# A change to a kernel

A Trainium2 kernel in raw Bass. Each change is traced through the code before it is run; then its result is given, and at the end why.

## The inputs

From the reference program:

~~~python
D_MODEL = 1024
BATCH = 1
SEQ = 256
DEPTH = 2
N_BRANCH = 4
BRANCH_W = 512
NORM_EPS = 1e-6
LRU_HEADS = 8
LRU_HD = BRANCH_W // LRU_HEADS
CONV_W = 4
LRU_C = 8.0
S5_GROUP = 16
S5_GROUPS = BRANCH_W // S5_GROUP
S5_STATE = 64
RET_HEADS = 4
RET_HD = BRANCH_W // RET_HEADS
RET_CHUNK = 128
RET_ROPE_BASE = 10000.0
NSA_HEADS = 8
NSA_KV_HEADS = 2
NSA_HD = BRANCH_W // NSA_HEADS
NSA_GQA = NSA_HEADS // NSA_KV_HEADS
CMP_LEN = 32
CMP_STRIDE = 16
CMP_HIDDEN = 256
SLC_BLOCK = 64
SLC_TOPK = 16
WIN = 512
Q_BLOCK = 128
ROPE_THETA = 500000.0
ROPE_DIM = NSA_HD // 4
FORCE_SCORE = 1e4
NEG = -1e30
NSA_KV_W = 6 * NSA_KV_HEADS * NSA_HD
IN_SIZES = (BRANCH_W, BRANCH_W, 3 * BRANCH_W, NSA_HEADS * NSA_HD, NSA_KV_W, 3 * NSA_HEADS,
            N_BRANCH * BRANCH_W, N_BRANCH * D_MODEL)
D_IN = sum(IN_SIZES)
kernel_name = 'hybrid_lru_s5_retention_nsa_block'
~~~

The reference program's inputs, by name, type and shape:

~~~text
x: float32 [1, 256, 1024]
norm_g: float32 [2, 1024]
w_in: float32 [2, 1024, 10008]
lru_conv_w: float32 [2, 4, 512]
lru_conv_b: float32 [2, 512]
lru_wa: float32 [2, 8, 64, 64]
lru_ba: float32 [2, 512]
lru_wx: float32 [2, 8, 64, 64]
lru_bx: float32 [2, 512]
lru_lambda: float32 [2, 512]
s5_lambda_re: float32 [2, 32, 64]
s5_lambda_im: float32 [2, 32, 64]
s5_b_re: float32 [2, 32, 64, 16]
s5_b_im: float32 [2, 32, 64, 16]
s5_c_re: float32 [2, 32, 16, 64]
s5_c_im: float32 [2, 32, 16, 64]
s5_log_dt: float32 [2, 32]
s5_d: float32 [2, 512]
s5_w_glu: float32 [2, 512, 1024]
s5_b_glu: float32 [2, 1024]
nsa_pos_k: float32 [2, 32, 64]
nsa_pos_v: float32 [2, 32, 64]
nsa_ck_w1: float32 [2, 2048, 256]
nsa_ck_w2: float32 [2, 256, 64]
nsa_cv_w1: float32 [2, 2048, 256]
nsa_cv_w2: float32 [2, 256, 64]
w_branch: float32 [2, 4, 512, 1024]
w_out: float32 [2, 1024, 1024]
final_norm_g: float32 [1024]
~~~

## The kernel

This version passes the check below. Parts that the changes do not touch are left out, as marked.

~~~python
import math
from contextlib import ExitStack
import numpy as np
import concourse.bass as bass
from concourse import mybir
P = 128
D = 1024
T = 256
TT = T // P
DEPTH = 2
BW = 512
KD = D // P
KB = BW // P
# ... lines 14 to 22 left out
CMP_W = 280
# ... lines 24 to 26 left out
CHUNKS = [("u_s5", 8, 512), ("cmp", 8, CMP_W), ("u_lru", 8, 512), ("ret_v", 8, 512), ("nsa_kv", 8, 512),
          ("ck", 16, 256), ("gate_s5", 8, 512), ("cv", 16, 256), ("gate_lru", 8, 512),
          ("merge_s5_0", 8, 512), ("merge_s5_1", 8, 512), ("ret_q", 8, 512), ("ret_k", 8, 512),
# ... lines 30 to 36 left out
CHUNK = {name: c for c, (name, _, _) in enumerate(CHUNKS)}
BRANCHES = ["s5", "lru", "ret", "nsa"]
UNITS, UNIT_END, UNIT_USED = [], [], []
for _c, (_name, _kt, _w) in enumerate(CHUNKS):
    if _name not in ("ck", "cv"):
        _k0 = 4 if _name[-1] == "b" and _name[:3] == "out" else 0
        UNITS += [(_c, k, 2, _w) for k in range(_k0, _k0 + _kt, 2)]
    UNIT_END.append(len(UNITS))
NU = len(UNITS)
for _u in range(NU):
    UNIT_USED.append((UNIT_USED[-1] if _u else 0) + (_u + 1 != UNIT_END[UNITS[_u][0]]))
# ... lines 48 to 53 stand in the diff
PI2_A = 6.28125
PI2_B = 0.0019350051879882812
PI2_C = TWO_PI - PI2_A - PI2_B
TURN = 6.2831845
ROUND = 12582912.0
# ... lines 59 to 100 left out
def hybrid_trunk(nc, a, out):
# ... lines 102 to 104 left out
    with ctx:
        def sb(name, shape, dt=f32):
            return ctx.enter_context(nc.sbuf_tensor(name, shape, dt))
        sems = []
        def sem(name):
            sems.append(ctx.enter_context(nc.semaphore(name)))
            return sems[-1]
        const = sb("const", [P, N_CONST])
        x = sb("x", [P, TT, D])
        raw = sb("raw", [P, N_RAW, 1024])
        w_hi = sb("w_hi", [P, N_SPLIT, 1024], f32r)
# ... lines 116 to 121 stand in the diff
        mt = sb("mt", [P, 2, TT, 512])
        gate = sb("gate", [P, 2, KB, T])
        rows = sb("rows", [P, P])
        rows2 = sb("rows2", [32, P])
        dt_in = sb("dt_in", [P, 2])
        vec = sb("vec", [P, V_ROWS])
# ... lines 128 to 136 left out
        u_lru = sb("u_lru", [P, KB, T + 3])
        ret_v = sb("ret_v", [P, TT, BW])
# ... lines 139 to 155 left out
        M = ctx.enter_context(nc.psum_tensor("M", [P, 4, 512], f32))
# ... lines 157 to 159 left out
        def S(i, n=1):
# ... lines 161 to 191 left out
        ro = u_lru[:, :, :].rearrange("p a b -> p (a b)")[:, 0:1024]
# ... lines 193 to 206 left out
        MF = M[:, :, :].rearrange("p b n -> p (b n)")
        g_row = kd[:, :, :, :, :, :].rearrange("p a y h u d -> p (a y h u d)")
        x_loaded, const_loaded = (ctx.enter_context(nc.semaphore(n)) for n in ("x_loaded", "const_loaded"))
        b_loaded, c_loaded, wl_loaded, cw1_loaded, cw_loaded = (sem(n) for n in (
            "b_loaded", "c_loaded", "wl_loaded", "cw1_loaded", "cw_loaded"))
        raw_loaded = [sem(f"raw_loaded{i}") for i in range(N_RAW)]
        hi_done, lo_done, unit_used = sem("hi_done"), sem("lo_done"), sem("unit_used")
        chunk_done = sem("chunk_done")
# ... lines 215 to 221 stand in the diff
        ang_ready, trig_done, bu_done, bu_used, h_done, y_done = (sem(n) for n in (
            "ang_ready", "trig_done", "bu_done", "bu_used", "h_done", "y_done"))
        y_used, s5_split = sem("y_used"), sem("s5_split")
        z_arg, z_tanh, z_ready, z_hi, z_lo = (sem(n) for n in ("z_arg", "z_tanh", "z_ready", "z_hi", "z_lo"))
        cmp_read, cmpT_done, blk_ready = (sem(n) for n in ("cmp_read", "cmpT_done", "blk_ready"))
        hid_tm_ready, hidT_done, hid_arg, hid_tanh, hid_ready = (sem(n) for n in (
            "hid_tm_ready", "hidT_done", "hid_arg", "hid_tanh", "hid_ready"))
        gate_tanh, mt_free = (sem(n) for n in ("gate_tanh", "mt_free"))
        yg_ready, yg_hi, yg_lo = (sem(n) for n in ("yg_ready", "yg_hi", "yg_lo"))
        xc_ready, lru_mm, lru_act, lru_m2, lru_sqrt = (sem(n) for n in ("xc_ready", "lru_mm", "lru_act", "lru_m2", "lru_sqrt"))
        rope_ready, qkT_done, qkT_ready = sem("rope_ready"), sem("qkT_done"), sem("qkT_ready")
        rs_done, rs_ready, ro_done, rvar, rrstd, rn_ready, rnT_done, yr_ready = (sem(n) for n in (
            "rs_done", "rs_ready", "ro_done", "rvar", "rrstd", "rn_ready", "rnT_done", "yr_ready"))
        nrope_ready, nT_done, nT_ready = (sem(n) for n in (
            "nrope_ready", "nT_done", "nT_ready"))
        cw_done, kc_ready, vbd_ready, kcT_done, kcT_ready = (sem(n) for n in (
            "cw_done", "kc_ready", "vbd_ready", "kcT_done", "kcT_ready"))
        cs_done, cs_sub, cs_exp, cp_ready, cpT_done, cpT_ready, co_done, no_cmp = (sem(n) for n in (
            "cs_done", "cs_sub", "cs_exp", "cp_ready", "cpT_done", "cpT_ready", "co_done", "no_cmp"))
        at_even, at_s, at_max, at_exp, at_pT, at_pT_ready, at_o, at_no = (sem(n) for n in (
            "at_even", "at_s", "at_max", "at_exp", "at_pT", "at_pT_ready", "at_o", "at_no"))
        noT_done = sem("noT_done")
        mT_done, mhi_done, mlo_done = sem("mT_done"), sem("mhi_done"), sem("mlo_done")
        out_token, x_half = sem("out_token"), sem("x_half")
        STAGE = ("vectors_loaded", "raw_first", "dt_rows", "vecT", "vec_ready", "sq", "msq", "var", "rstd", "g_loaded")
        nxt = {n: sem("next_" + n) for n in STAGE}
        first = {n: ctx.enter_context(nc.semaphore("first_" + n)) for n in STAGE}
        normed, stored = (ctx.enter_context(nc.semaphore(n)) for n in ("normed", "stored"))
        raw_target = []
        _count = [0] * N_RAW
        for u, (c, _, _, _) in enumerate(UNITS):
            if u >= N_FIRST:
                _count[u % N_RAW] += 32 if c == CHUNK["cmp"] else 16
            raw_target.append(_count[u % N_RAW])
        def ch(name):
            return CHUNK[name] + 1
        def wait_unit_read(eng, u):
            c = UNITS[u][0]
            if u + 1 == UNIT_END[c]:
                eng.wait_ge(chunk_done, c + 1)
            else:
                eng.wait_ge(unit_used, UNIT_USED[u])
# ... lines 264 to 271 left out
        def flat(t):
            return t.rearrange("p a b -> p (a b)")
        def gated_features(name):
            return {"s5": flat(gate[:, 0]), "lru": flat(gate[:, 1]), "ret": flat(qT[:, :, :]), "nsa": MF[:, 1024:2048]}[name]
        def bc(ap, shape):
            return ap.to_broadcast(shape)
        def load_unit(sp, u, l, signal):
            c, k, n, w = UNITS[u]
            name = CHUNKS[c][0]
            dst = raw[:, u % N_RAW, 0:n * w].rearrange("p (k n) -> p k n", k=n)
            def load(d, src):
                sp.dma_start(d, src.rearrange("(k p) n -> p k n", p=P)).then_inc(signal, 16)
            def w_in(col, width, d=None):
                load(dst if d is None else d, a["w_in"][l][k * P:(k + n) * P, col:col + width])
            kind = name.split("_")[0]
            half = 512 * int(name[4] if kind == "out" else name[-1]) if kind in ("merge", "branch", "out") else 0
            if kind == "u":
                w_in(COL_S5 if name == "u_s5" else COL_LRU, w)
            elif kind == "ret":
                w_in(COL_RET + BW * "qkv".index(name[-1]), w)
            elif name == "nsa_q":
                w_in(COL_NQ, w)
            elif name == "nsa_kv":
                w_in(COL_KV, w)
            elif name == "cmp":
# ... lines 297 to 309 left out
        def load_vectors(sp, l, signal):
            def load(dst, src):
                sp.dma_start(dst, src).then_inc(signal, 16)
# ... lines 313 to 333 left out
        def keep_vectors(stage):
            nc.vector.tensor_copy(vec[:, :], M[:, 0, 0:V_ROWS])
            nc.vector.tensor_copy(flat(pos[:, :, :]), M[:, 0, P:P + 32]).then_inc(stage["vec_ready"], 1)
# ... lines 337 to 345 left out
        def inverse_root(gp, stage):
            gp.wait_ge(stage["var"], 1)
            nc.gpsimd.tensor_tensor(st[:, 2:4], st[:, 0:2], m_half[:, 0:2], ALU.pow).then_inc(stage["rstd"], 1)
        with nc.Block() as block:
            @block.sync
            def _(sp):
                sp.dma_start(x[:, :, :], a["x"][0].rearrange("(t p) d -> p t d", p=P)).then_inc(x_loaded, 16)
                sp.wait_ge(first["dt_rows"], 1)
                sp.dma_start(const[:, :], a["constants"]).then_inc(const_loaded, 16)
                load_vectors(sp, 0, first["vectors_loaded"])
                for u in range(N_FIRST):
                    load_unit(sp, u, 0, first["raw_first"])
                sp.wait_ge(first["raw_first"], RAW_ALL)
            @block.gpsimd
            def _(gp):
                gp.memset(half_pi[:, :], math.pi / 2)
                gp.memset(m_half[:, :], -0.5)
                gp.memset(wa[:], 0.0)
                gp.memset(wx[:], 0.0)
                gp.memset(rows[:], 0.0).then_inc(first["dt_rows"], 1)
                gp.wait_ge(first["dt_rows"], 1)
                inverse_root(gp, first)
# ... lines 368 to 385 left out
        with nc.Fori(0, DEPTH) as l:
            with nc.Block() as block:
                @block.sync
                def _(sp):
                    def load_cw1(name):
                        for n in range(4):
                            sp.dma_start(cw1(n).rearrange("p (k n) -> p k n", k=4),
                                         a[f"nsa_{name}_w1"][l][512 * n:512 * n + 512, :].rearrange("(k p) n -> p k n", p=P)
                                         ).then_inc(cw1_loaded, 16)
                    for u in range(N_FIRST, N_RAW):
                        load_unit(sp, u, l, raw_loaded[u])
                    for f, name in enumerate(("s5_b_re", "s5_b_im")):
                        sp.dma_start(b_nat[:, f], a[name][l].rearrange("(s g) n c -> (g n) s c", g=2)).then_inc(b_loaded, 16)
                    for f, name in enumerate(("s5_c_re", "s5_c_im")):
                        for g in range(2):
                            sp.dma_start(c_nat[:, f, :, g], a[name][l].rearrange("(q r) c n -> (r c) q n", q=KB)).then_inc(c_loaded, 16)
                    cw1_at = {UNIT_END[CHUNK["u_lru"]] + 3: "ck", UNIT_END[CHUNK["gate_s5"]] + 2: "cv"}
                    for u in range(N_RAW, NU):
                        if u in cw1_at:
                            name = cw1_at[u]
                            if name == "ck":
                                sp.wait_ge(xT_done, 4)
                            else:
                                sp.wait_ge(chunk_done, ch("ck"))
                            load_cw1(name)
                        if u == UNIT_END[CHUNK["nsa_kv"]]:
                            for tile, name in ((wa, "lru_wa"), (wx, "lru_wx")):
                                for g in range(2):
                                    sp.dma_start(tile[64 * g:64 * g + 64, :, 64 * g:64 * g + 64],
                                                 a[name][l].rearrange("(t g) i j -> g i t j", g=2)[g]).then_inc(wl_loaded, 16)
                            for m, name in enumerate(("nsa_ck_w2", "nsa_cv_w2")):
                                sp.dma_start(cw2[:, m], a[name][l].rearrange("(k p) d -> p k d", p=P)).then_inc(cw_loaded, 16)
                        if u == UNIT_END[CHUNK["merge_nsa_0"]]:
# ... lines 419 to 428 stand in the diff
                @block.gpsimd
# ... lines 430 to 443 stand in the diff
                    split_lo(NU)
                    inverse_root(gp, nxt)
                @block.scalar
                def _(act):
                    done = [0]
                    def run(out_, in_, func, signal=None, **kw):
                        i = nc.scalar.activation(out_, in_, func, **kw)
# ... lines 451 to 464 stand in the diff
                    cast_units(2)
                    act.wait_ge(lam_abs, 1)
                    run(S(1)[:, 0:4], S(0)[:, 0:4], ACT.Exp, lam_exp, scale=-1.0)
                    run(S(8), vec[:, V_DT:V_ROWS], ACT.Exp, dt_exp)
                    for k in range(KD):
                        if k % 2 == 0:
                            act.wait_ge(xT_done, k // 2 + 1)
# ... lines 472 to 477 stand in the diff
                    act.wait_ge(th_ready, 1)
                    run(S(13), S(12), ACT.Abs, th_sin)
                    act.wait_ge(th_sin, 1)
                    run(S(14), S(13), ACT.Sin, th_sin, bias=half_pi[:, 0:1], scale=-1.0)
                    run(S(15), S(12), ACT.Sin, th_sin)
                    cast_units(N_SPLIT)
                    def trig(p):
                        act.wait_ge(ang_ready, p + 1)
                        run(ang_s, ang_a, ACT.Abs, trig_done)
                        run(cos_sin[:, p % 2, 1], ang_a, ACT.Sin, trig_done, scale=TURN)
                        act.wait_ge(trig_done, 3 * p + 1)
                        run(cos_sin[:, p % 2, 0], ang_s, ACT.Sin, trig_done, scale=-TURN, bias=half_pi[:, 0:1])
                    next_cast("u_s5")
                    run(flat(u_s5[:, :, :]), pr("u_s5")[:, :], ACT.Copy)
                    run(flat(u_hi[:, :, :]), pr("u_s5")[:, :], ACT.Copy, evac("u_s5"))
                    act.wait_ge(bT_done, 1)
                    run(bT_hi[:, :, :, :].rearrange("p f q n -> p (f q n)"), MF[:, 1024:2048], ACT.Copy, bcT_ready)
                    act.wait_ge(cT_done, 1)
                    run(cT[:, :, :, :].rearrange("p f q n -> p (f q n)"), MF[:, 0:1024], ACT.Copy, bcT_ready)
                    cast_units(UNIT_END[CHUNK["u_s5"]] + N_SPLIT)
                    trig(0)
                    next_cast("cmp")
                    cm = pr("cmp")[:, :].rearrange("p (a n) -> p a n", a=TT)
                    run(cmp_tm, cm[:, :, 0:256], ACT.Copy, cmp_read)
                    run(bgate[:, :, :], cm[:, :, 256:CMP_W], ACT.Tanh, cmp_read, scale=0.5)
                    trig(1)
                    act.wait_ge(cmpT_done, 1)
                    for h in range(NKV):
                        for s in range(2):
                            run(x2[64 * s:64 * s + 64, :, h, :],
                                pr("cmp")[64 * h:64 * h + 64, 0:512].rearrange("p (m t s) -> p m t s", m=2, s=2)[:, :, :, s],
                                ACT.Copy, evac("cmp") if h and s else None)
                    next_cast("u_lru")
                    run(u_lru[:, :, 3:T + 3], pr("u_lru")[:, :].rearrange("p (t n) -> p t n", t=KB), ACT.Copy, evac("u_lru"))
                    trig(2)
                    next_cast("ret_v")
                    run(flat(ret_v[:, :, :]), pr("ret_v")[:, :], ACT.Copy, evac("ret_v"))
                    next_cast("nsa_kv")
                    kv = pr("nsa_kv")[:, :].rearrange("p (a y o h d) -> p a y o h d", a=TT, y=2, o=2, h=NKV)
                    for t in range(TT):
                        for dup in range(2):
                            run(kd[:, t, :, :, dup, :], kv[:, t, :, 0], ACT.Copy)
                        run(nv[:, t].rearrange("p (y h) d -> p y h d", y=2), kv[:, t, :, 1], ACT.Copy,
                            evac("nsa_kv") if t else None)
                    trig(3)
                    def hidden(m, name):
                        next_cast(name)
                        run(hid_tm[:, m, :], pr(name)[0:32, 0:256], ACT.Copy, hid_tm_ready)
                        act.wait_ge(hidT_done, m + 1)
                        run(hid_y[:, 64 * m:64 * m + 64], pr(name)[:, 512:576], ACT.Copy, evac(name))
                    hidden(0, "ck")
                    def gate_chunk(name):
# ... lines 530 to 533 left out
                        run(flat(gate[:, i % 2]), pr("gate_" + name)[:, :], ACT.Tanh, gate_tanh, scale=0.5)
                    def merge_chunk(name, half):
# ... lines 536 to 542 left out
                        run(flat(mt[:, half]), pr(full)[:, :], ACT.Tanh, evac(full), scale=0.5)
                    def hi_of_gated(name):
# ... lines 545 to 551 left out
                        run(flat(ys_hi[:, :, :]), gated_features(name), ACT.Copy, yg_hi)
# ... lines 553 to 612 left out
                    run(flat(nqT[:, :, :]), MF[:, 1024:2048], ACT.Copy, nT_ready)
                    run(flat(l_m), flat(l_m), ACT.Sqrt, lru_sqrt, scale=0.25)
# ... lines 615 to 619 left out
                    run(kcT[:, :], M[:, 1, 0:32], ACT.Copy, kcT_ready)
                    cast_units(UNIT_END[CHUNK["merge_lru_1"]])
                    act.wait_ge(rnT_done, 1)
                    run(flat(qT[:, :, :]), MF[:, 1024:2048], ACT.Copy, yr_ready)
# ... lines 624 to 627 left out
                    run(cmp_pT, M[:, 3, 0:256], ACT.Copy, cpT_ready)
                    def cast_room(name, read=0):
                        cast_units(min(NU, UNIT_END[CHUNK[name]] + read + N_SPLIT))
# ... lines 631 to 655 left out
                    for half in range(2):
                        act.wait_ge(mT_done, half + 1)
                        run(flat(h_hi[:, 4 * half:4 * half + 4, :]), MF[:, 1024 * half:1024 * half + 1024], ACT.Copy, mhi_done)
                        if not half:
                            cast_units(UNIT_END[CHUNK["branch_nsa_1"]] + N_SPLIT)
                    cast_units(NU)
# ... lines 662 to 666 left out
                def _(dve):
# ... lines 668 to 673 left out
                    v.memset(u_lru[:, :, 0:3], 0.0)
# ... lines 675 to 678 left out
                    lam, lam_i, lam_r = vec[:, V_LAM:V_LAM + 4], vec[:, V_LI:V_LI + 16], vec[:, V_LR:V_LR + 16]
                    v.scalar_tensor_tensor(S(0)[:, 0:4], lam, -1.0, lam, ALU.mult, ALU.max).then_inc(lam_abs, 1)
                    v.tensor_scalar(S(3)[:, 0:8], vec[:, V_BA:V_BA + 8], 0.5, None, ALU.mult)
                    v.tensor_scalar(S(5)[:, 0:4], vec[:, V_BGLU + 4:V_BGLU + 8], 0.5, None, ALU.mult)
                    v.tensor_scalar(S(11), lam_r, -1e-4, None, ALU.min)
                    dve.wait_ge(dt_exp, 1)
                    link(v.tensor_tensor(S(19), lam_i, S(8), ALU.mult))
                    v.tensor_tensor(S(9), S(11), S(8), ALU.mult).then_inc(mag_arg, 1)
                    link(v.tensor_scalar(S(18), S(19), 1.0 / TWO_PI, None, ALU.mult))
                    link(v.tensor_scalar(S(18), S(18), ROUND, ROUND, ALU.add, ALU.subtract))
                    for part in (PI2_A, PI2_B, PI2_C):
                        link(v.scalar_tensor_tensor(S(19), S(18), -part, S(19), ALU.mult, ALU.add))
                    v.tensor_scalar(S(12), S(19), 3.1415925, -3.1415925, ALU.min, ALU.max).then_inc(th_ready, 1)
                    for k in range(KD):
                        dve.wait_ge(hhi_done, k // 2 * 2 + 2)
                        v.scalar_tensor_tensor(h_lo[:, k, :], M[:, k // 2, (k % 2) * T:(k % 2 + 1) * T],
                                               vec[:, V_NORM + k:V_NORM + k + 1], h_hi[:, k, :].bitcast(f32),
                                               ALU.mult, ALU.subtract).then_inc(hlo_done, 1)
                    dve.wait_ge(th_ready, 1)
                    link(v.tensor_scalar(S(19), S(12), 1.0 / TWO_PI, None, ALU.mult))
                    link(v.tensor_scalar(S(16), S(19), 4096.0, ROUND, ALU.mult, ALU.add))
                    link(v.tensor_scalar(S(16), S(16), ROUND, 1.0 / 4096.0, ALU.subtract, ALU.mult))
                    link(v.tensor_tensor(S(17), S(19), S(16), ALU.subtract))
                    def angles(p):
                        if p:
# ... lines 704 to 711 left out
                        link(v.tensor_scalar(ang_s, ang_s, ROUND, ROUND, ALU.add, ALU.subtract))
                        link(v.tensor_tensor(ang_a, ang_a, ang_s, ALU.subtract))
# ... lines 714 to 723 left out
                    link(v.tensor_scalar(S(20), S(20), 1.0, None, ALU.subtract))
# ... lines 725 to 733 left out
                    link(v.tensor_tensor(S(25), S(25), S(27), ALU.subtract))
# ... lines 735 to 739 left out
                    for f, (b0, b1, op) in enumerate(((0, 1, ALU.subtract), (1, 0, ALU.add))):
# ... lines 741 to 753 left out
                    v.tensor_tensor(flat(u_lo[:, :, :]), flat(u_s5[:, :, :]), flat(u_hi[:, :, :]).bitcast(f32), ALU.subtract).then_inc(s5_split, 1)
                    dve.wait_ge(bcT_ready, 1)
                    v.tensor_tensor(bT_lo[:, :, :, :].rearrange("p f q n -> p (f q n)"), MF[:, 1024:2048],
                                    bT_hi[:, :, :, :].rearrange("p f q n -> p (f q n)").bitcast(f32), ALU.subtract).then_inc(s5_split, 1)
                    def scan_pair(p, between=()):
# ... lines 759 to 761 left out
                        re, im = M[:, 0:2, 0:T], M[:, 0:2, T:2 * T]
# ... lines 763 to 772 left out
                        link(v.tensor_tensor(t2, t2, t3, ALU.subtract))
# ... lines 774 to 788 left out
                        v.scalar_tensor_tensor(h_im, h_im, -1.0, t2, ALU.mult, ALU.subtract).then_inc(h_done, 1)
                    def s5_out(q):
                        dve.wait_ge(y_done, 2 * q + 2)
                        v.scalar_tensor_tensor(y_s5[:, q, :], u_s5[:, q, :], vec[:, V_D + q:V_D + q + 1],
                                               M[:, 2 + q % 2, 0:T], ALU.mult, ALU.add).then_inc(y_used, 1)
# ... lines 794 to 803 left out
                    def lo_of_gated(name):
                        i = BRANCHES.index(name)
                        dve.wait_ge(yg_hi, i + 1)
                        v.tensor_tensor(flat(ys_lo[:, :, :]), gated_features(name), flat(ys_hi[:, :, :]).bitcast(f32),
                                        ALU.subtract).then_inc(yg_lo, 1)
# ... lines 809 to 837 left out
                    dve.wait_ge(evac("cmp"), ev("cmp"))
# ... lines 839 to 903 left out
                    v.tensor_tensor(flat(ys_lo[:, :, :]), yf, flat(ys_hi[:, :, :]).bitcast(f32), ALU.subtract).then_inc(z_lo, 1)
                    dve.wait_ge(evac("u_lru"), ev("u_lru"))
# ... lines 906 to 930 left out
                    dve.wait_ge(evac("nsa_kv"), ev("nsa_kv"))
# ... lines 932 to 942 left out
                    v.scalar_tensor_tensor(flat(l_m), flat(l_r), 1.0, flat(l_m), ALU.add, ALU.mult).then_inc(lru_m2, 1)
# ... lines 944 to 948 left out
                    def decay_scores(h):
# ... lines 950 to 954 left out
                        v.tensor_tensor(ret_s[:, h % 2, T:T + P], M[:, h % 2, T:T + P], dec[:, 0:P], ALU.mult).then_inc(rs_ready, 1)
# ... lines 956 to 1010 left out
                    v.tensor_tensor(cs2, cs2, bc(st[:, 8:24].unsqueeze(2), [P, 16, 16]), ALU.subtract).then_inc(cs_sub, 1)
# ... lines 1012 to 1039 left out
                    def attention_out(i):
# ... lines 1041 to 1047 left out
                        src = M[:, 3, :].rearrange("p (a g d) -> p a g d", a=TT, g=4)
# ... lines 1049 to 1080 left out
                    for half in range(2):
# ... lines 1082 to 1084 left out
                        v.tensor_tensor(flat(h_lo[:, 4 * half:4 * half + 4, :]), MF[:, 1024 * half:1024 * half + 1024],
                                        flat(h_hi[:, 4 * half:4 * half + 4, :]).bitcast(f32), ALU.subtract).then_inc(mlo_done, 1)
# ... lines 1087 to 1099 left out
                def _(pe):
                    mm = nc.tensor.matmul
                    def tr(dst, src, rows_=P):
                        return nc.tensor.transpose(dst, src, ident[0:rows_, 0:rows_])
                    def split_product(dst, left, right, start, stop):
                        for n, (i, j) in enumerate(((0, 0), (0, 1), (1, 0))):
                            last = mm(dst, left[i], right[j], start=start and n == 0, stop=stop and n == 2, skip_group_check=True)
                        return last
                    def chunk(name, part=2):
                        c = CHUNK[name]
                        _, kt, w = CHUNKS[c]
                        u0 = UNIT_END[c - 1] if c else 0
                        n_units = UNIT_END[c] - u0
                        kind = name.split("_")[0]
                        todo = part if isinstance(part, range) else {
                            0: range(n_units // 2), 1: range(n_units // 2, n_units), 2: range(n_units)}[part]
                        ps = pr(name)
                        if c >= 2 and todo[0] == 0 and name not in ("out_0b", "out_1b"):
                            pe.wait_ge(evacuated[c % 2], c // 2)
# ... lines 1119 to 1126 stand in the diff
                                if name == "u_s5":
                                    pe.wait_ge(hlo_done, k + 1)
                                def wt(lo, hi):
# ... lines 1130 to 1136 stand in the diff
                                    for m in range(4):
                                        last = split_product(ps[:, m * T:(m + 1) * T], wt(m * P, (m + 1) * P), ht(0, T, (ys_hi, ys_lo)), st_ and m % 2 == 0, sp_)
                                else:
                                    pair = (ys_hi, ys_lo) if kind == "branch" else (h_hi, h_lo)
                                    for t in range(TT):
                                        last = split_product(ps[:, 512 * t:512 * t + w], ht(t * P, (t + 1) * P, pair), wt(0, w), st_, sp_)
# ... lines 1143 to 1146 left out
                    def compress(m, name):
# ... lines 1148 to 1152 left out
                        for k in range(16):
                            last = mm(pr(name)[0:32, 0:256], flat(nqT[:, :, :])[:, (16 * m + k) * 32:(16 * m + k + 1) * 32],
# ... lines 1155 to 1158 left out
                        for k in range(2):
                            last = tr(pr(name)[:, 512 + 32 * k:544 + 32 * k], hid_tm[:, m, k * P:(k + 1) * P], 32)
                        last.then_inc(hidT_done, 1)
                    def last_chunk():
                        u0 = UNIT_END[CHUNK["out_0b"]]
# ... lines 1164 to 1175 stand in the diff
                        if k % 4 == 0:
                            pe.wait_ge(x_norm, TT * (k // 4 + 1))
                        for t in range(TT):
                            last = tr(M[:, k // 2, (k % 2) * T + t * P:(k % 2) * T + (t + 1) * P], merged[:, t, k * P:(k + 1) * P])
                        if k % 2:
# ... lines 1181 to 1186 stand in the diff
                            last = tr(M[:, 2 + f, q * P:(q + 1) * P],
                                      b_exp[:, f, 4 * q:4 * q + 4].rearrange("p s g c -> p (s g c)"))
                    last.then_inc(bT_done, 1)
                    pe.wait_ge(c_ready, 2)
                    for f in range(2):
                        for q in range(KB):
                            last = tr(M[:, f, q * P:(q + 1) * P], c_nat[:, f, q].rearrange("p g n -> p (g n)"))
                    last.then_inc(cT_done, 1)
                    def state_inputs(p):
# ... lines 1196 to 1201 left out
                        for j in range(2):
                            r = slice(32 * (2 * (p % 2) + j), 32 * (2 * (p % 2) + j) + 32)
                            for f in range(2):
                                last = split_product(M[:, j, f * T:(f + 1) * T], (bT_hi[r, f, q, :], bT_lo[r, f, q, :]),
                                                     (u_hi[r, q, :], u_lo[r, q, :]), True, True)
                        last.then_inc(bu_done, 1)
                    def state_outputs(p):
# ... lines 1209 to 1212 left out
                        for j in range(2):
                            r = slice(32 * (2 * (p % 2) + j), 32 * (2 * (p % 2) + j) + 32)
                            dst = M[r, 2 + q % 2, 0:T]
                            for f in range(2):
                                last = mm(dst, cT[:, f, q, r], s5_h[:, p % 2, f, j, :], start=f == 0, stop=f == 1)
                        last.then_inc(y_done, 1)
                    chunk("cmp")
                    state_inputs(0)
                    chunk("u_lru", 0)
                    pe.wait_ge(cmp_read, 2)
                    for m in range(2):
                        for t in range(TT):
                            at = (2 * m + t) * P
                            last = tr(pr("cmp")[:, at:at + P], cmp_tm[:, t, m * P:(m + 1) * P])
                    last.then_inc(cmpT_done, 1)
                    chunk("u_lru", 1)
                    chunk("ret_v", 0)
                    state_inputs(1)
                    chunk("ret_v", 1)
                    state_outputs(0)
                    chunk("nsa_kv", 0)
                    state_inputs(2)
                    chunk("nsa_kv", 1)
# ... lines 1236 to 1239 left out
                    chunk("gate_s5", 0)
                    hidden_T(0, "ck")
                    state_inputs(4)
                    chunk("gate_s5", 1)
# ... lines 1244 to 1246 left out
                    chunk("gate_lru", 0)
                    hidden_T(1, "cv")
                    chunk("gate_lru", 1)
                    state_outputs(4)
                    chunk("merge_s5_0", 0)
                    state_inputs(6)
                    chunk("merge_s5_0", 1)
                    state_outputs(5)
                    chunk("merge_s5_1", 0)
                    state_inputs(7)
                    chunk("merge_s5_1", 1)
# ... lines 1258 to 1289 left out
                    def ret_scores(h):
# ... lines 1291 to 1293 left out
                        mm(M[:, h % 2, T:T + P], kT[:, h, P:T], qT[:, h, P:T], start=True, stop=True).then_inc(rs_done, 1)
                    def ret_out(h):
# ... lines 1296 to 1299 left out
                        mm(M[:, 3, e], ret_s[:, h % 2, T:T + P], ret_v[:, 1, e], start=False, stop=True).then_inc(ro_done, 1)
# ... lines 1301 to 1324 left out
                    tr(M[:, 1, 0:32], kc[:, :, :].rearrange("p u d -> p (u d)"), 32).then_inc(kcT_done, 1)
# ... lines 1326 to 1339 left out
                    blocks_T(1024, flat(gate[:, 0])).then_inc(rnT_done, 1)
# ... lines 1341 to 1371 left out
                    def attention_product(i):
# ... lines 1373 to 1375 left out
                        for b, g in enumerate((0, 2, 1, 3)):
                            mm(M[:, 3, g * HD:(g + 1) * HD], probT[:, 8 + b, :], nv[:, 0, i, :], start=True, stop=True)
                            mm(M[:, 3, 256 + g * HD:256 + (g + 1) * HD], probT[:, 2 * b, :], nv[:, 0, i, :], start=True, stop=False)
                            last = mm(M[:, 3, 256 + g * HD:256 + (g + 1) * HD], probT[:, 2 * b + 1, :], nv[:, 1, i, :], start=False, stop=True)
# ... lines 1380 to 1408 left out
                    for t in range(TT):
                        last = mm(M[:, t, :], cmp_pT[:, t * P:(t + 1) * P], vbd[:, :, :].rearrange("p h d -> p (h d)"), start=True, stop=True)
# ... lines 1411 to 1413 left out
                    blocks_T(1024, flat(gate[:, 1])).then_inc(noT_done, 1)
# ... lines 1415 to 1431 left out
            with nc.Block() as block:
                @block.gpsimd
                def _(gp):
                    gp.sem_clear(range(sems[0].num, sems[-1].num + 1))
        with nc.Block() as block:
            @block.sync
            def _(sp):
                for t in range(TT):
                    sp.wait_ge(normed, t + 1)
                    sp.dma_start(out[0, t * P:(t + 1) * P, :], merged[:, t, :]).then_inc(stored, 16)
                sp.wait_ge(stored, 16 * TT)
# ... lines 1443 to 1448 left out
        "s5_lambda_re", "s5_lambda_im", "s5_b_re", "s5_b_im", "s5_c_re", "s5_c_im", "s5_log_dt", "s5_d",
        "s5_w_glu", "s5_b_glu", "nsa_pos_k", "nsa_pos_v", "nsa_ck_w1", "nsa_ck_w2", "nsa_cv_w1", "nsa_cv_w2",
        "w_branch", "w_out", "final_norm_g"]
def kernel(**inputs):
    import numpy as _np
# ... lines 1454 to 1460 stand in the diff
           for n, v in arrays.items()}
    result = nc.dram_tensor("out", (1, T, D), _mybir.dt.float32, kind="ExternalOutput").ap()
    hybrid_trunk(nc, aps, result)
    r = _run(nc, [{f"in_{n}": v for n, v in arrays.items()}], core_ids=[0])
    return r.results[0]["out"]
~~~

## The check

Each version is built for the chip and then run in the instruction-level simulator with its race detector on. The run must end, and the outputs must be finite and agree with the reference within bounds. A version can fail by a data race, a semaphore race, a deadlock, NaN or inf, wrong values, a read of memory that it has not written, or a refusal by the build. The simulator fills memory that was never written with NaN and refuses most reads of bytes that still belong to an earlier tile.

## Change 1, to the kernel above

~~~diff
--- before.py
+++ after.py
@@ -48,6 +48,10 @@
 N_RAW = 4
 N_FIRST = 2
 N_SPLIT = 5
+NATIVE = ("cmp", "u_lru", "ret_v", "nsa_kv", "gate_s5", "gate_lru", "merge_s5_0", "merge_s5_1")
+SPLIT_UNITS = [u for u in range(NU) if CHUNKS[UNITS[u][0]][0] not in NATIVE]
+def splits(upto):
+    return sum(u < upto for u in SPLIT_UNITS)
 V_NORM, V_CONV, V_CONVB, V_BA, V_BX, V_LAM, V_D, V_BGLU, V_LR, V_LI, V_DT, V_ROWS = (
     0, 8, 24, 28, 32, 36, 40, 44, 52, 68, 96, 112)
 TWO_PI = 2.0 * math.pi
@@ -116,6 +120,7 @@
         w_lo = sb("w_lo", [P, N_SPLIT, 1024], f32r)
         h_hi = sb("h_hi", [P, KD, T], f32r)
         h_lo = sb("h_lo", [P, KD, T], f32r)
+        h_full = sb("h_full", [P, KD, T])
         ys_hi = sb("ys_hi", [P, KB, T], f32r)
         ys_lo = sb("ys_lo", [P, KB, T], f32r)
         merged = sb("merged", [P, TT, D])
@@ -215,7 +220,7 @@
         evacuated = [sem("evacuated0"), sem("evacuated1")]
         dve_order = sem("dve_order")
         x_norm, xT_done = sem("x_norm"), sem("xT_done")
-        hhi_done, hlo_done = sem("hhi_done"), sem("hlo_done")
+        hhi_done, hlo_done, hfull_done = sem("hhi_done"), sem("hlo_done"), sem("hfull_done")
         lam_abs, lam_exp, dt_exp, mag_arg, mag_exp = (sem(n) for n in ("lam_abs", "lam_exp", "dt_exp", "mag_arg", "mag_exp"))
         th_ready, th_sin = sem("th_ready"), sem("th_sin")
         b_ready, c_ready, bT_done, cT_done, bcT_ready = (sem(n) for n in ("b_ready", "c_ready", "bT_done", "cT_done", "bcT_ready"))
@@ -419,10 +424,13 @@
                             sp.wait_ge(nT_done, 2)
                             sp.dma_start(g_row, a["final_norm_g"].unsqueeze(0).to_broadcast([P, D])).then_inc(nxt["g_loaded"], 16)
                             load_vectors(sp, (l + 1) % DEPTH, nxt["vectors_loaded"])
-                        sp.wait_ge(lo_done, u - N_RAW + 1)
+                        if u - N_RAW in SPLIT_UNITS:
+                            sp.wait_ge(lo_done, splits(u - N_RAW + 1))
+                        else:
+                            wait_unit_read(sp, u - N_RAW)
                         load_unit(sp, u, l, raw_loaded[u % N_RAW])
                     for u in range(N_FIRST):
-                        sp.wait_ge(lo_done, max(w for w in range(NU) if w % N_RAW == u) + 1)
+                        sp.wait_ge(lo_done, splits(max(w for w in range(NU) if w % N_RAW == u) + 1))
                         load_unit(sp, u, (l + 1) % DEPTH, nxt["raw_first"])
                     sp.wait_ge(nxt["g_loaded"], 16)
                     sp.wait_ge(nxt["raw_first"], RAW_ALL)
@@ -430,14 +438,15 @@
                 def _(gp):
                     done = [0]
                     def split_lo(upto):
-                        for u in range(done[0], upto):
+                        for s in range(done[0], splits(upto)):
+                            u = SPLIT_UNITS[s]
                             c, _, n, w = UNITS[u]
-                            gp.wait_ge(hi_done, u + 1)
-                            if u >= N_SPLIT:
-                                wait_unit_read(gp, u - N_SPLIT)
-                            nc.gpsimd.tensor_tensor(w_lo[:, u % N_SPLIT, 0:n * w], raw[:, u % N_RAW, 0:n * w],
-                                                    w_hi[:, u % N_SPLIT, 0:n * w].bitcast(f32), ALU.subtract).then_inc(lo_done, 1)
-                        done[0] = max(done[0], upto)
+                            gp.wait_ge(hi_done, s + 1)
+                            if s >= N_SPLIT:
+                                wait_unit_read(gp, SPLIT_UNITS[s - N_SPLIT])
+                            nc.gpsimd.tensor_tensor(w_lo[:, s % N_SPLIT, 0:n * w], raw[:, u % N_RAW, 0:n * w],
+                                                    w_hi[:, s % N_SPLIT, 0:n * w].bitcast(f32), ALU.subtract).then_inc(lo_done, 1)
+                        done[0] = max(done[0], splits(upto))
                     split_lo(UNIT_END[CHUNK["merge_lru_0"]] + 1)
                     gp.wait_ge(rvar, 1)
                     nc.gpsimd.tensor_tensor(st[:, 88:96], st[:, 80:88], m_half[:, :], ALU.pow).then_inc(rrstd, 1)
@@ -451,14 +460,15 @@
                         if signal is not None:
                             i.then_inc(signal, 1)
                     def cast_units(upto):
-                        for u in range(done[0], upto):
+                        for s in range(done[0], splits(upto)):
+                            u = SPLIT_UNITS[s]
                             c, _, n, w = UNITS[u]
                             if u >= N_FIRST:
                                 act.wait_ge(raw_loaded[u % N_RAW], raw_target[u])
-                            if u >= N_SPLIT:
-                                wait_unit_read(act, u - N_SPLIT)
-                            run(w_hi[:, u % N_SPLIT, 0:n * w], raw[:, u % N_RAW, 0:n * w], ACT.Copy, hi_done)
-                        done[0] = max(done[0], upto)
+                            if s >= N_SPLIT:
+                                wait_unit_read(act, SPLIT_UNITS[s - N_SPLIT])
+                            run(w_hi[:, s % N_SPLIT, 0:n * w], raw[:, u % N_RAW, 0:n * w], ACT.Copy, hi_done)
+                        done[0] = max(done[0], splits(upto))
                     def next_cast(name):
                         cast_units(min(NU, UNIT_END[CHUNK[name]] + N_SPLIT - 1))
                         act.wait_ge(chunk_done, ch(name))
@@ -472,6 +482,9 @@
                         run(h_hi[:, k, :], M[:, k // 2, (k % 2) * T:(k % 2 + 1) * T], ACT.Copy, hhi_done,
                             scale=vec[:, V_NORM + k:V_NORM + k + 1])
                     cast_units(3)
+                    for k in range(KD):
+                        run(h_full[:, k, :], M[:, k // 2, (k % 2) * T:(k % 2 + 1) * T], ACT.Copy, hfull_done,
+                            scale=vec[:, V_NORM + k:V_NORM + k + 1])
                     act.wait_ge(mag_arg, 1)
                     run(S(10), S(9), ACT.Exp, mag_exp)
                     nc.scalar.preload_act_table_set("silu_and_others")
@@ -1119,8 +1132,11 @@
                         for n in todo:
                             u = u0 + n
                             _, k0, nk, _ = UNITS[u]
-                            pe.wait_ge(lo_done, u + 1)
-                            s = u % N_SPLIT
+                            if name in NATIVE:
+                                pe.wait_ge(raw_loaded[u % N_RAW], raw_target[u])
+                            else:
+                                pe.wait_ge(lo_done, splits(u + 1))
+                            s = splits(u) % N_SPLIT
                             for kk in range(nk):
                                 k = k0 + kk
                                 st_, sp_ = k == 0, k == (KD if kind == "out" else kt) - 1
@@ -1130,7 +1146,17 @@
                                     return tuple(t[:, s, kk * w + lo:kk * w + hi] for t in (w_hi, w_lo))
                                 def ht(lo, hi, pair=(h_hi, h_lo)):
                                     return tuple(t[:, k, lo:hi] for t in pair)
-                                if kind == "u" or name in ("gate_s5", "gate_lru"):
+                                if name in NATIVE:
+                                    rw = raw[:, u % N_RAW, kk * w:(kk + 1) * w]
+                                    if name in ("u_lru", "gate_s5", "gate_lru"):
+                                        for m in range(4):
+                                            last = mm(ps[:, m * T:(m + 1) * T], rw[:, m * P:(m + 1) * P], h_full[:, k, :],
+                                                      start=st_ and m % 2 == 0, stop=sp_, skip_group_check=True)
+                                    else:
+                                        for t in range(TT):
+                                            last = mm(ps[:, 512 * t:512 * t + w], h_full[:, k, t * P:(t + 1) * P], rw,
+                                                      start=st_, stop=sp_, skip_group_check=True)
+                                elif kind == "u" or name in ("gate_s5", "gate_lru"):
                                     for m in range(4):
                                         last = split_product(ps[:, m * T:(m + 1) * T], wt(m * P, (m + 1) * P), ht(0, T), st_ and m % 2 == 0, sp_)
                                 elif kind == "glu":
@@ -1164,12 +1190,12 @@
                         for t in range(TT):
                             for u in range(u0, NU):
                                 if t == 0:
-                                    pe.wait_ge(lo_done, u + 1)
+                                    pe.wait_ge(lo_done, splits(u + 1))
                                 for kk in range(2):
                                     k = UNITS[u][1] + kk
                                     last = split_product(pr("out_1b")[:, 512 * t:512 * t + 512],
                                                          tuple(h[:, k, t * P:(t + 1) * P] for h in (h_hi, h_lo)),
-                                                         tuple(w[:, u % N_SPLIT, kk * 512:kk * 512 + 512] for w in (w_hi, w_lo)),
+                                                         tuple(w[:, splits(u) % N_SPLIT, kk * 512:kk * 512 + 512] for w in (w_hi, w_lo)),
                                                          False, k == KD - 1)
                             last.then_inc(out_token, 1)
                     for k in range(KD):
@@ -1181,6 +1207,7 @@
                             last.then_inc(xT_done, 1)
                     chunk("u_s5")
                     pe.wait_ge(hlo_done, KD)
+                    pe.wait_ge(hfull_done, KD)
                     pe.wait_ge(b_ready, 2)
                     for f in range(2):
                         for q in range(KB):
@@ -1454,7 +1481,7 @@
     import concourse.bacc as _bacc
     from concourse import mybir as _mybir
     from concourse.bass_utils import run_bass_kernel_spmd as _run
-    nc = _bacc.Bacc("TRN2", target_bir_lowering=False, num_devices=1)
+    nc = _bacc.Bacc("TRN2", target_bir_lowering=False, num_devices=1, dynamic_dma_scratch_size=4096)
     arrays = {name: _np.ascontiguousarray(inputs[name]) for name in _INS}
     arrays["constants"] = shape_constants()
     aps = {n: nc.dram_tensor(f"in_{n}", v.shape, _mybir.dt.from_np(v.dtype), kind="ExternalInput").ap()
~~~

### Trace

1. The diff, in order.
 - Constants: `NATIVE` names 8 chunks. `SPLIT_UNITS` holds the other units and `splits(upto)` counts them.
 - Buffer `h_full` [P, 8, 256] f32, 8192 bytes per partition.
 - Semaphore `hfull_done`, made with `sem`.
 - sync: a reload of `raw` waits on `lo_done` at `splits(...)`, or on `wait_unit_read` for a native unit. The tail loads use `splits`.
 - gpsimd and scalar: `split_lo` and `cast_units` walk `s`, so the slots of `w_hi` and `w_lo` become `s % 5`.
 - scalar: eight Copies from `M` into `h_full` after `cast_units(3)`.
 - tensor: native chunks wait on `raw_loaded` and multiply `raw` by `h_full`. Split chunks use slot `splits(u) % 5`. `last_chunk` follows suit, and there is a wait on `hfull_done`.
 - build: `dynamic_dma_scratch_size=4096`.

2. Unit numbers. `ck` and `cv` add no units, and each kt=8 chunk has four. So u_s5 is 0-3, cmp 4-7, u_lru 8-11, ret_v 12-15, nsa_kv 16-19, gate_s5 20-23, gate_lru 24-27, merge_s5_0 28-31, merge_s5_1 32-35 and ret_q 36-39. `SPLIT_UNITS` begins 0,1,2,3,36,37. Unit 36 has `splits(36)=4`, slot 4; unit 37 has s=5, slot 0. Producer s=5 waits for `SPLIT_UNITS[0]` to be read, and the matmul's slot for unit 37 is `splits(37)%5 = 0`. For every split unit, `splits(u)` equals its s, so all three engines agree. `done[0]` is now in units of s at both its uses.

3. Is `raw` reloaded too early? Unit 4 goes to slot 0 after `lo_done >= splits(1) = 1`; gpsimd has then read unit 0, having waited for `hi_done >= 1`. Unit 8 waits for unit 4: `UNIT_USED[4]` is 4 (units 0,1,2 and 4), so `unit_used >= 4`. Unit 11 waits for unit 7, the last of cmp: `chunk_done >= 2`. Unit 36 waits for unit 32, and unit 39 waits for unit 35 through `chunk_done`. The `unit_used` increment itself stands in left-out lines, unchanged. The tail waits name the last unit of each slot, in the split region, and `splits(w+1)` counts it.

4. Can a wait on `raw_loaded` be met by the wrong increments? Slot 0: unit 0 came through `raw_first`, unit 4 adds 32 (target 32), unit 8 adds 16 (target 48). The DMAs of unit 8 are issued only after the tensor engine has passed 32 and read unit 4. DMAs of two units never overlap on one `raw_loaded` semaphore. The two DMAs of cmp share it, but the wait is for their full sum. The Trainium skill's DMA page warns about intermediate values; no wait here uses one. Closed by `wait_unit_read(sp, u - N_RAW)`.

5. Are the native operands legal? `raw` and `h_full` are both plain f32, with no mix with f32r. Widths: cmp moves 280 columns (slices 0:280 and 280:560 of 1024), others 512, u_lru 256; each output is within one 2 KiB bank. In the u_lru form `ps` columns m*256 place m=0,1 in one bank and m=2,3 in the next, and `st_ and m % 2 == 0` starts each bank once, as the split form does. cmp writes at 512*t. The values are the unrounded product.

6. Is `h_full` written before it is read? The first native chunk is cmp, which follows `pe.wait_ge(hfull_done, KD)` on the tensor queue. The eight Copies each increment `hfull_done`, giving 8 = KD. `h_full` is rewritten only in the next trip, in a new Block. `hfull_done` is appended to `sems`, within the cleared range.

7. Does the tensor engine overwrite `M` under the new reads? The transposes of `b_exp` into banks 2 and 3, and of `c_nat` into 0 and 1, follow both `hlo_done >= 8` and `hfull_done >= 8`. Ordered.

8. Deadlock? The tensor engine needs `lo_done >= 4` for unit 3; its cast sits in `cast_units(N_SPLIT)` after the `h_full` Copies, which wait on nothing new. `next_cast("merge_s5_1")` casts u < 40: unit 39 needs unit 35 read, meaning merge_s5_1 done, which the same helper waits for next. `next_cast("merge_s5_0")` reaches u < 36 and adds no cast. The sync queue at u=26 waits for `ck`, which the tensor engine does before gate_s5. Some cast calls near merge_s5 stand in left-out lines, so this closes only for printed calls.

9. Space. `h_full` takes 8192 bytes. The Trainium skill's SBUF page gives 16 KiB for the DMA scratch; a reduction to 4096 would free 12288. The printed DMAs are all issued by sync, so no printed gpsimd DMA needs the ring. The total cannot be formed.

10. The `h_full` Copies against their neighbour on VectorE. ScalarE reads `M[:, k // 2, ...]` for k=0..7 again, banks 0,0,1,1,2,2,3,3. VectorE reads the same banks for `h_lo`, after only `dve.wait_ge(hhi_done, k // 2 * 2 + 2)`. What orders the two sets of reads? VectorE's waits concern the `h_hi` Copies: for k=0 it waits for 2, although `h_hi[0]` needs only 1. The pair wait therefore makes ScalarE finish both reads of bank 0 before VectorE enters it. The transposes do not explain it, since `xT_done` is already counted per pair.

11. Does something order the second pass? On ScalarE, between `h_hi[7]` and `h_full[0]`, stands `cast_units(3)`, that is s=2, u=2: a wait on `raw_loaded[2] >= 16` and no wait at all on `hlo_done`. On VectorE nothing waits on `hfull_done`. So `h_full[k]` and `h_lo[k]` are unordered in every bank, both ways, on all 128 partitions. For k=6, for example, `h_lo[6]` waits for `hhi_done >= 8`, which is met before ScalarE starts `h_full[0]`; VectorE's read of bank 3 may then run beside ScalarE's reads of `h_full[6]` or `[7]`.

12. Is a read beside a read harmless? The bytes are not changed, so as an ordinary race it would be. The Trainium skill's PSUM page, however, counts ScalarE-read with VectorE-read on one bank and quadrant as a collision, with wrong data for colliding readers. By rough timing ScalarE does one 1024-wide cast (about 1 µs) before `h_full[0]`, and VectorE may trail by a similar time, so true overlap is possible, not certain. A checker that goes by order finds the pair; one that goes by simulated time may not.

13. Removed waits. Native matmuls no longer wait on `lo_done`, which implied ScalarE progress. Their PSUM reuse is still held by `evacuated[c % 2]` for c >= 2, and cmp (c=1) writes its set first in the trip. Sync's cw1 and cw2 loads now follow later reads than before (unit 10 read at u=15, earlier only through unit 5), so they are no earlier.

14. Weighing. Slots, semaphore targets, operands and `h_full` all close. One unordered pair remains: ScalarE's second pass over banks 0-3 of `M` against VectorE's `h_lo` reads, with the old pair wait defeated. A PSUM bank conflict is forecast, with real doubt whether the check reports two reads.

Verdict before the run: it fails with a data race (chance of passing: 45 in 100).

### Result

The version failed with a data race.

~~~text
PsumBankConflict: PSUM bank conflict (core 0): Activation READ(M) and the earlier DVE READ(M) both use PSUM bank 4, partitions 0-31, and nothing orders them: the earlier instruction is DVE instruction #24 and engine Activation is only synchronized with DVE instructions through #11.
Prior Instruction I-1632 : DVE TensorScalarPtr wait:S[hhi_done]>=2 out=[dt.float32r@h_lo_set+256:[[2048, 128], [1, 256]]] in=[dt.float32@M_set+256:[[2048, 128], [1, 256]], dt.float32@vec_set+1:[[112, 128], [1, 1]], dt.float32@h_hi_set+256:[[2048, 128], [1, 256]]] op0=AluOpType.mult reverse0=False op1=AluOpType.subtract reverse1=False apply_transpose=False is_tensor_scalar_addr=False is_scalar_tensor_tensor=True is_tensor_tensor_scan=False negate_second_output=False  update:S[hlo_done]++1
Current Instruction I-1138 : ACT Activation out=[dt.float32@h_full_set:[[2048, 128], [1, 256]]] in=[dt.float32@M_set:[[2048, 128], [1, 256]], 0, dt.float32@vec_set:[[112, 128], [1, 1]], 0] func=ActivationFunctionType.Copy  update:S[hfull_done]++1
~~~

## Trying a fix

Steps 10 to 12 found this. The current read is `h_full[0]`. The prior DVE read, at `M_set+256` with `hhi_done>=2`, is `h_lo[1]`; both are in bank 4. ScalarE must wait for both `hlo_done` increments of each pair before its second pass enters that bank.

~~~diff
--- before.py
+++ after.py
@@ -484,4 +484,5 @@
                     cast_units(3)
                     for k in range(KD):
+                        act.wait_ge(hlo_done, k // 2 * 2 + 2)
                         run(h_full[:, k, :], M[:, k // 2, (k % 2) * T:(k % 2 + 1) * T], ACT.Copy, hfull_done,
                             scale=vec[:, V_NORM + k:V_NORM + k + 1])
~~~

The waits are for 2, 2, 4, 4, 6, 6, 8 and 8, so both `h_lo` reads of a bank end before `h_full` enters it. VectorE needs only `dt_exp` and `hhi_done` from ScalarE up to there, both signalled earlier, so no cycle closes. No space or count changes. The risk is a second fault: native chunks lost the order that `lo_done` implied, and some cast calls and waits stand in left-out lines. Chance of passing: 77 in 100.

The patched version passed the check.

The run confirms that the wait orders the second pass and that nothing else in the change fails the check; the patched version was not run on a chip. It is a cure: each bank's reads are ordered, and `h_full` and the native matmuls stay. Within one bank the `h_full` Copies no longer run beside the `h_lo` reads; in different banks they still may, since `h_full[0]` waits only for `hlo_done >= 2`. "VectorE needs only `dt_exp` and `hhi_done`" rested partly on left-out lines; the pass shows no deadlock there.

## Why change 1 failed

The deciding rule is in the Trainium skill's PSUM page: a ScalarE read and a VectorE read on one bank and quadrant collide, and colliding readers mostly get wrong data. Before the change, ScalarE at this stage read each bank only for its two `h_hi` Copies, and VectorE's wait for that pair kept the engines apart. A chip would be harmed whenever the reads overlap in time; whether they would was not run.

The trace in hindsight. Step 11 decided it, and its statement that the reads are unordered in every bank covers the pair that the run reported. One detail of step 5 is false: `gate_s5` and `gate_lru` take the same form as `u_lru`, so they move 256 columns and not 512. Each output still fits one bank, so the step's conclusion holds.

The result settles step 12's doubt: the checker goes by order and reports two reads. The patched version keeps the native matmuls, slots, waits on units and scratch size, so the doubts of steps 8 and 9 about deadlock and space do not fail the check there. Step 8 rested partly on cast calls in left-out lines, and step 13 on the unseen `pr` for where cmp writes.

To carry over. When a change gives ScalarE a second pass over PSUM banks that VectorE also reads, check for a wait between the two engines' reads, because read against read on one bank and quadrant collides, and a wait that covered the first pass does not cover the second.
